# A change to a kernel

A Trainium2 kernel in raw Bass. Each change is traced through the code before it is run; then its result is given, and at the end why.

## The inputs

From the reference program:

~~~python
D_MODEL = 1024
BATCH = 1
SEQ = 256
DEPTH = 2
N_META = 16
BLOCK = 128
PAD = BLOCK - N_META
ROPE_THETA = 10000.0
NORM_EPS = 1e-6
MASK_VALUE = -1e30
MLA_HEADS = 8
MLA_Q_LORA = 256
MLA_KV_LORA = 128
MLA_NOPE = 64
MLA_ROPE = 32
MLA_V = 64
MLA_QK = MLA_NOPE + MLA_ROPE
SB_HEADS = 8
SB_HEAD_DIM = 64
DIFF_HEADS = 4
DIFF_HEAD_DIM = 64
DIFF_V_DIM = 2 * DIFF_HEAD_DIM
N_BRANCHES = 3
MLA_OUT = MLA_HEADS * MLA_V
SB_OUT = SB_HEADS * SB_HEAD_DIM
DIFF_QK = DIFF_HEADS * 2 * DIFF_HEAD_DIM
DIFF_OUT = DIFF_HEADS * DIFF_V_DIM
BRANCH_WIDTH = MLA_OUT + SB_OUT + DIFF_OUT
D_FF = 4 * D_MODEL
IN_SIZES = (MLA_Q_LORA, MLA_KV_LORA, MLA_ROPE,
            SB_OUT, SB_OUT, SB_OUT,
            DIFF_QK, DIFF_QK, DIFF_OUT,
            N_BRANCHES * D_MODEL)
IN_COLS = sum(IN_SIZES)
MOBA_HEAD_DIM = 128
MOBA_HEADS = D_MODEL // (2 * MOBA_HEAD_DIM)
MOBA_BLOCK = 256
MOBA_TOPK = 3
MOBA_QBLOCK = 32
GLA_DV = 128
GLA_HEADS = D_MODEL // (2 * GLA_DV)
GLA_DK = GLA_DV // 2
def setup_inputs(seed=0):
    out = dict(first_inputs(seed))
    for name, value in second_inputs(seed + 1).items():
        if name != "x":
            out[name + "_2"] = value
    return out
def setup_inputs(seed=0):
    import zlib
    import numpy as np
    out = dict(_drawn_inputs(seed))
    spreads = {}
    factors = {'mla_cq_norm_g': 8.0,
     'mla_ckv_norm_g': 6.136,
     'mla_q_norm_g': 8.0,
     'mla_k_norm_g': 7.693,
     'diff_q_norm_g': 3.447,
     'diff_k_norm_g': 3.57,
     'diff_out_norm_g': 3.11,
     'gate_b': 6.011,
     'rpe_bias_2': 10.772,
     'ev_gk_b_2': 8.0,
     'ev_norm_2': 27.923,
     'od_a_log_2': 3.989,
     'od_norm_2': 34.313}
    for name, (base, spread) in spreads.items():
        noise = np.random.default_rng([zlib.crc32(name.encode()), seed]).standard_normal(out[name].shape)
        drawn = base * np.exp(spread * noise) if base else spread * noise
        out[name] = __import__('jax').numpy.asarray(drawn.astype(out[name].dtype))
    for name, factor in factors.items():
        out[name] = (out[name] * factor).astype(out[name].dtype)
    return out
~~~

## The kernel

This version passes the check below. Parts that the changes do not touch are left out, as marked.

~~~python
import math
from contextlib import contextmanager
import numpy as np
import concourse.bass as bass
from concourse import mybir
F32 = mybir.dt.float32
ALU = mybir.AluOpType
ACT = mybir.ActivationFunctionType
AX = mybir.AxisListType.X
P = 128
D = 1024
DC = D // P
SEQ = 256
META = 16
T = META + SEQ
DEPTH = 2
# ... lines 17 to 26 left out
NE, TOPK, NG = 64, 6, 8
ROUTED_SCALE = 2.5
ALPHA = float((2 * DEPTH) ** 0.25)
CH = 64
WSLOT = 2048
BIG = 1e30
GROUP = 32
FOUR, HALVES, MOST = (0, 1, 2, 3), (0, 0, 1, 1), (0, 0, 0, 1)
BODY = (HALVES, FOUR, MOST, MOST, HALVES)
BODIES = 5
UNITS = 1 + len(BODY) * BODIES + 1
STATIC = 1 + len(BODY)
NOV = SEQ * TOPK // (GROUP + 1)
NU = UNITS + NOV // 2 + 2
RING = 12
OUTSIDE = 512
# ... lines 43 to 56 left out
def groups():
    n_first, n_most, n_half = 4, 2 * BODIES, 4 * BODIES
    ranks = {"first": iter(range(n_first)), 3: iter(range(n_first, n_first + n_most)),
# ... lines 60 to 69 left out
def shape_constants():
# ... lines 71 to 118 left out
    more = [(2 * u + g // 2, g % 2) for u in range(NU - UNITS) for g in range(4)]
# ... lines 120 to 125 left out
    at, out = 0, {}
# ... lines 127 to 147 left out
def dense_parts():
    def wide(name, index, c0, n, rows=D, step=256, r0=0):
        return [(name, index, r0, rows, c0 + s * step, step) for s in range(n)]
    parts = []
    for L in range(DEPTH):
        sb_qk, sb_v, dq, dk, dv, gate = [wide("w_in", L, c0, n) for c0, n in (
            (416, 4), (1440, 2), (1952, 2), (2464, 2), (2976, 2), (3488, 12))]
# ... lines 155 to 161 left out
        parts += wide("w_out", L, 0, 4) + wide("w_ff1", L, 0, 16)
        for i in range(4):
            parts += [("w_ff2", L, 1024 * s, 1024, 256 * i, 256) for s in range(4)]
    shared = [wide(f"sh_w_{n}_2", L, 0, 1) if n != "down" else wide("sh_w_down_2", L, 0, 1, 256, D)
              for L in range(DEPTH) for n in ("gate", "up", "down")]
# ... lines 167 to 177 stand in the diff
    out[:, 0:k * n] = w.reshape(k, P, n).transpose(1, 0, 2).reshape(P, k * n)
    return out
class Done:
    def __init__(self, nc, name, known):
        self.sem, self.n, self.known = nc.alloc_semaphore(name), 0, known.get(name, {})
        self.at, self.turns, self.loop = {}, {}, None
    def up(self, instruction, *what):
        instruction.then_inc(self.sem, 1)
        self.n += 1
        if what:
            self.at[what] = self.n
        return self.n
    def mark(self, *what):
        self.at[what] = self.n
    def of(self, *what):
        return self.known.get(what, 1)
# ... lines 194 to 198 left out
    def turns_of(self, *what):
        return self.known.get(("turns",) + what, 1)
# ... lines 201 to 213 left out
def take_turns(parts):
    while parts:
        parts = [p for p in parts if next(p, "end") != "end"]
def build(nc, io, out_ap, known):
    te, ve, ac, po, sp = nc.tensor, nc.vector, nc.scalar, nc.gpsimd, nc.sync
    sb = nc.alloc_sbuf_tensor
    PS = nc.alloc_psum_tensor("PS", [P, 8, 512], F32)
    CST, COLS, ROWS = sb("CST", [P, max(CONST_N, LATE + LATE_N)], F32), sb("COLS", [P, COL_N], F32), sb("ROWS", [P, ROW_N], F32)
    RTR, GKW, RPE = sb("RTR", [P, DEPTH, DC, NE], F32), sb("GKW", [16, 256], F32), sb("RPE", [32, 4], F32)
    NTI = sb("NTI", [P, DEPTH], mybir.dt.int32)
# ... lines 224 to 226 left out
    X, H = sb("X", [P, DC, T], F32), sb("H", [P, DC, T], F32)
# ... lines 228 to 233 left out
    AR = sb("AR", [P, ARENA_N], F32)
    WD, WM = sb("wdense", [P, 4, WSLOT], F32), sb("wmoe", [P, 6, WSLOT], F32)
# ... lines 236 to 238 left out
    dense = Ring(WD, 4, [nc.alloc_semaphore(f"dense_landed{s}") for s in range(4)])
# ... lines 240 to 244 left out
    EPOCHS = DEPTH + 1
    PES = [Done(nc, f"pe_done{e}", known) for e in range(EPOCHS)]
    VES = [Done(nc, f"ve_done{e}", known) for e in range(EPOCHS)]
# ... lines 248 to 258 left out
    def area(at, *dims):
        n = int(np.prod(dims))
        assert at + n <= ARENA_N, (at, n)
        return flat(AR[:, at:at + n], n, *dims[:-1])
    def cst(name, parts=P):
        a, w = CONST_AT[name]
        return CST[0:parts, a:a + w]
# ... lines 266 to 274 left out
    def ps(*what):
        return PS[:, bank_of.get(what, 0), :]
    ident, ones = cst("ident"), cst("ones")
    ONE = EPSC[:, 2:3]
    S = SEQ
# ... lines 280 to 343 left out
    E_LG, E_BC, E_KE, E_QE, E_KN = [area(14080 + 512 * j, 2, S) for j in range(5)]
    E_DL, E_KNT, E_OG = area(16640, 2, 4), area(16648, 2, S), area(17160, 4, S)
    E_ATM, E_STA = area(18184, 4, 2, CH), area(18696, 2, P)
    skew = nc.dram_tensor("skew", (P, 4, 512), F32, kind="Internal").ap()
# ... lines 348 to 373 left out
    ar = At()
    M_SC, M_SE, M_WT = ar.get(2, NE), ar.get(2, 72), ar.get(2, NE)
    M_G8, M_GS, M_GM = ar.get(2, 8, 8), ar.get(2, 12), ar.get(2, 8)
    M_M8, M_RP, M_Y = ar.get(2, 8), ar.get(2, 72), ar.get(2, D)
    M_SEL, M_WC = ar.get(2, NE), ar.get(2, 4, 2)
    M_HT, M_EX, M_XG, M_XT = ar.get(2, D), ar.get(2, 2, S), ar.get(DC, P), ar.get(D)
    M_PM, M_PWT, M_IW = ar.get(2, 4, GROUP), ar.get(2, P), ar.get(NU, 2)
    M_RKG, M_WTG = ar.get(2, 4 * NU), ar.get(2, 4 * NU)
    M_TURN, M_RKT, M_ONE = ar.get(2 * S), ar.get(S), ar.get(4 * UNITS)
    M_KEY, M_CMP, M_COL = ar.get(NE), ar.get(NE), ar.get(16)
    M_MORE, M_BELOW, M_RKO = ar.get(4 * (NU - UNITS)), ar.get(4 * (NU - UNITS)), ar.get(S)
    M_NT, M_EVEN, M_ABOVE = ar.get(2), ar.get(NU - UNITS), ar.get(4)
    M_IX = sb("IX", [P, 2], mybir.dt.uint32)
    M_NUM = ar.get(SEQ)
    tokens = [nc.dram_tensor(f"tokens{L}", (SEQ, D), F32, kind="Internal").ap() for L in range(DEPTH)]
    tokens_stored = [nc.alloc_semaphore(f"tokens_stored{L}") for L in range(DEPTH)]
    numbered = [nc.alloc_semaphore(f"numbered{L}") for L in range(DEPTH)]
    first_numbered = [nc.alloc_semaphore(f"first_numbered{L}") for L in range(DEPTH)]
# ... lines 392 to 398 stand in the diff
    def ring_slot(r, at):
        if r < 6:
            return WM[:, r]
        if r < 8:
            return AR[:, AHEAD + (r - 6) * WSLOT:AHEAD + (r - 5) * WSLOT]
# ... lines 404 to 408 left out
    BODY_LOADS = []
    for o, kind in enumerate(BODY):
        BODY_LOADS += gate_up_loads(o, kind) + down_loads(o - 1, BODY[o - 1])
    PER_BODY = len(BODY_LOADS)
    assert PER_BODY % RING == 0 and BODY[-1] == HALVES
    MORE_AT = 4 + PER_BODY * BODIES
    def place(which, u, x, more=False):
# ... lines 416 to 421 left out
    def weights_at(L, e):
        return [io["experts"][L, bass.ds(e, 1), which].rearrange("o p w -> (o p) w") for which in range(3)]
    @contextmanager
    def repeat(engine, done, n, *what):
        before = done.n
# ... lines 427 to 430 left out
        done.turns[what] = done.n - before
        if isinstance(n, int):
            done.n = before + n * done.turns[what]
    def tensor_program():
        PE, VE, AC = PES[0], VES[0], ACS[0]
        owed, turn, held = [[] for _ in range(8)], [0], []
        uses = [0]
        def reader(j):
            return (VE, AC)[j % 2]
        def mm(out, lhsT, rhs, start=True, stop=True):
            return te.matmul(out, lhsT, rhs, start=start, stop=stop, skip_group_check=True)
        def transposed(out, src):
            n = src.shape[0]
            return te.matmul(out, src, ident[0:n, 0:n], start=True, stop=True, is_transpose=True, skip_group_check=True)
        def bank(what, *readers):
            while turn[0] % 8 in held:
                turn[0] += 1
            b = turn[0] % 8
            turn[0] += 1
            for done, label in owed[b]:
                te.wait_ge(done.sem, done.of(*label))
            owed[b] = [(done, what) for done in readers]
            assert what not in bank_of, what
            bank_of[what] = b
            return PS[:, b, :]
        def take(k, w):
            n = uses[0]
            uses[0] += 1
            te.wait_ge(*dense.landed(n))
            return dense.slot(n, k, w)
        def used(n=None):
            dense_at[uses[0] - 1 if n is None else n] = (PES.index(PE), PE.n)
        def sum_k(out, lhs, rhs, more=True):
            for j, (a, b) in enumerate(zip(lhs, rhs)):
                m = mm(out, a, b, start=j == 0, stop=j == len(lhs) - 1)
            return m
# ... lines 467 to 469 left out
        def feature_steps(what, src, kc, width, n_slots, readers, fresh=None):
# ... lines 471 to 483 left out
        def token_steps(what, src, kc, tiles, n_slots, readers, step=256, leave=()):
# ... lines 485 to 504 left out
        def to_feature(what, TMt, groups, d, readers, leave=()):
# ... lines 506 to 572 left out
            gate = feature_steps(("gate", L), H[:, :, lo:T], DC, T - lo, 12, lambda j: AC if j < 2 else reader(j))
# ... lines 574 to 1047 left out
        def moe_layer(L):
            o = [bank(("router", L, t), AC) for t in range(2)]
            for k in range(DC):
                te.wait_ge(AC.sem, AC.of("moe h", L, k))
# ... lines 1052 to 1058 stand in the diff
                    o = bank(what, AC)
# ... lines 1060 to 1139 stand in the diff
                PE.up(m, *what)
            def spread(kind):
                if kind == HALVES:
                    return [(0, 2 * GROUP, 0), (2 * GROUP, 2 * GROUP, 1)]
# ... lines 1144 to 1152 left out
            def down(kind, slots, what):
# ... lines 1154 to 1168 left out
            def slots(u, more=False, extra=0):
                def slot(which, x):
                    n = place(which, (0 if which < 2 else -1) if more else (u if which < 2 else u - 1), x, more)
                    te.wait_ge(experts_landed[L][n % RING], 16 * (n // RING + 1) + extra)
                    return ring_slot(n % RING, free)
                return slot
            def unit(what, kind, last, slots, landings, at):
                PE.at[what + ("added before",)] = PE.n - 1
                te.wait_ge(AC.sem, at(AC, what + ("x1 read before",)))
                gate_up(kind, slots, what + ("gu",))
                if last:
# ... lines 1180 to 1185 stand in the diff
                    te.wait_ge(VE.sem, at(VE, what + ("ye", 0)))
                    add_up(0, what + ("added",))
                te.wait_ge(AC.sem, at(AC, what + ("x0",)))
                gather(1, what + ("x1",))
                te.wait_ge(VE.sem, at(VE, what + ("chosen",)))
                if last:
                    te.wait_ge(VE.sem, at(VE, what + ("ye", 1)))
                numbers(*what, "numbers")
# ... lines 1194 to 1205 stand in the diff
            with repeat(te, PE, BODIES - 1, "units", L) as i:
                for o in range(len(BODY)):
                    u = STATIC + o
                    unit(("units", L, o), unit_kind(u), unit_kind(u - 1), slots(u, extra=16 * PER_BODY // RING * i),
                         16 * (u + 2) + 16 * len(BODY) * i, lambda done, label: done.of(*label) + done.turns_of("units", L) * i)
            PE.mark("before more", L)
            turns = te.value_load(NTI[0:1, L:L + 1], min_val=1, max_val=1 + NOV // 2)
# ... lines 1213 to 1215 left out
            te.wait_ge(VE.sem, VE.of("before more", L) + VE.turns_of("more", L) * turns)
            te.wait_ge(AC.sem, AC.of("before more", L) + AC.turns_of("more", L) * turns)
            def last_slot(which, x):
                n = place(which, 0, x, True)
                te.wait_ge(experts_landed[L][n % RING], 16 * (n // RING + 1))
                return ring_slot(n % RING, free)
            return turns, lambda: down(HALVES, last_slot, ("last down", L))
        def moe_end(L, turns, last_down):
            te.wait_ge(VE.sem, VE.of("last weights", L))
            last_down()
            te.wait_ge(tokens_landed[L], 16 * (UNITS + 1) + 16 * turns)
            for q in range(2):
                te.wait_ge(VE.sem, VE.of("last ye", L, q))
# ... lines 1229 to 1246 left out
        for L in range(DEPTH):
# ... lines 1248 to 1250 left out
        turns, last_down = moe_layer(0)
        PE, VE, AC = PES[1], VES[1], ACS[1]
        moe_end(0, turns, last_down)
        odd_mixer()
        turns, last_down = moe_layer(1)
        PE, VE, AC = PES[2], VES[2], ACS[2]
        moe_end(1, turns, last_down)
    def vector_program():
        PE, VE, AC = PES[0], VES[0], ACS[0]
        def own():
            ve.wait_ge(VE.sem, VE.so_far())
        def copy(what, dst, src):
            ve.wait_ge(PE.sem, PE.of(*what))
            VE.up(ve.tensor_copy(dst, src), *what)
# ... lines 1265 to 1327 left out
            ve.wait_ge(PE.sem, PE.of(*what, "turned"))
# ... lines 1329 to 1396 left out
                        ve.wait_ge(PE.sem, PE.of("gate", L, c))
                        VE.up(ve.tensor_scalar(gates(c)[:, 0, lo:T], ps("gate", L, c)[:, 0:T - lo], col("gate_b", 24 * L + c), None, ALU.add),
                              "gate", L, c)
# ... lines 1400 to 1713 left out
        def odd_mixer():
# ... lines 1715 to 1832 left out
            def gated():
                yield
                for q in range(2):
                    hs = slice(4 * q, 4 * q + 4)
                    ve.wait_ge(AC.sem, AC.of("odd gate", "sigmoid", q))
                    VE.up(ve.tensor_tensor(O_GATE[:, hs, :], O_GATE[:, hs, :], O_KV[:, 8 + 4 * q:12 + 4 * q, :], ALU.mult), "odd gated", q)
                yield
            def chunks():
                decayed = odd_tiles(0)[1]
                for n, (t, u) in enumerate(CHUNKS):
# ... lines 1843 to 1853 left out
                    if n < 2:
                        t1, u1 = CHUNKS[n + 1]
                        last = odd_tiles(t1)[0].rearrange("q (h p) c -> q p h c", p=2)[:, :, :, CH * u1 + CH - 1:CH * u1 + CH]
# ... lines 1857 to 1879 left out
                          gated(), chunks(), out()))
            mix_out(L, "odd out")
            layer_norm("odd ln")
# ... lines 1883 to 1888 stand in the diff
            for t in range(2):
                for g in range(NG):
# ... lines 1891 to 1897 stand in the diff
            own()
            for t in range(2):
                VE.up(ve.max(M_M8[:, t, :], M_GS[:, t, :]))
# ... lines 1901 to 1906 left out
            VE.up(ve.tensor_tensor(se, se, M_GM.unsqueeze(3).broadcast_to([P, 2, NG, 8]), ALU.subtract))
            own()
            for t in range(2):
                VE.up(ve.max(M_M8[:, t, :], M_SE[:, t, :]))
# ... lines 1911 to 1920 stand in the diff
            own()
            VE.up(ve.tensor_scalar(sm, sm, 1e-20, None, ALU.add))
            own()
            VE.up(ve.reciprocal(sm, sm))
            own()
# ... lines 1926 to 1935 stand in the diff
            ve.wait_ge(PE.sem, PE.of("counts", L))
            VE.up(ve.scalar_tensor_tensor(KEYC, o[:, 0:1], float(NE), cst("key_col", NE), ALU.mult, ALU.add))
            VE.up(ve.scalar_tensor_tensor(M_KEY[0:NE], o[:, NE:2 * NE], float(NE), cst("key_row", NE), ALU.mult, ALU.add))
            VE.up(ve.tensor_copy(CNT, o[:, 0:1]))
            own()
            VE.up(ve.tensor_scalar(M_CMP[0:NE], M_KEY[0:NE], KEYC, None, ALU.is_gt))
            own()
# ... lines 1943 to 1995 stand in the diff
            VE.up(ve.tensor_copy(FROM, o[0:NE, 0:1]))
            VE.up(ve.tensor_scalar(M_EVEN, cst("more_entry")[:, 0:n:4], o[:, 1:2], None, ALU.is_lt))
            own()
            VE.up(ve.tensor_tensor(TO, FROM, XE, ALU.add))
# ... lines 2000 to 2009 left out
            VE.up(ve.tensor_copy(NTI[:, L:L + 1], M_NT[:, 1:2]), "turns", L)
            ve.wait_ge(PE.sem, PE.of("more groups", L))
# ... lines 2012 to 2014 left out
            VE.up(ve.tensor_copy(EIDI[:, 4 * UNITS:4 * NU], o[:, 4 * n:5 * n]), "entries", L)
# ... lines 2016 to 2018 left out
            def pair(what, p, before, at):
                VE.at[what + ("numbers before",)] = VE.n
                if before:
                    ve.wait_ge(PE.sem, at(PE, what + ("added before",)))
                    weights_turned(p - 1)
                choose(p + 2, *what, "chosen")
                ve.wait_ge(AC.sem, at(AC, what + ("sigmoid",)))
                VE.up(ve.tensor_tensor(M_HM, M_HM, PS[:, B_GU, 0:256], ALU.mult))
                own()
                VE.up(ve.tensor_tensor(M_HM, M_HM, PS[:, B_GU, 256:512], ALU.mult), *what, "hidden")
# ... lines 2029 to 2032 left out
                ve.wait_ge(PE.sem, at(PE, what + ("numbers",)))
# ... lines 2034 to 2043 left out
            turns = ve.value_load(NTI[0:1, L:L + 1], min_val=1, max_val=1 + NOV // 2)
            with repeat(ve, VE, turns, "more", L) as i:
                pair(("more", L), i + (UNITS - 1), True, lambda done, label: done.of(*label) + done.turns_of("more", L) * i)
            ve.wait_ge(PE.sem, PE.of("before more", L) + PE.turns_of("more", L) * turns)
            ve.wait_ge(AC.sem, AC.of("before more", L) + AC.turns_of("more", L) * turns)
# ... lines 2049 to 2071 left out
        for L in range(DEPTH):
            first_layer(L)
        VE.mark("even h")
        for L, q in ((0, 4), (1, 1), (1, 4)):
# ... lines 2076 to 2080 left out
        PE, VE, AC = PES[1], VES[1], ACS[1]
# ... lines 2082 to 2084 left out
        PE, VE, AC = PES[2], VES[2], ACS[2]
        moe_end(1, last_weights)
    def scalar_program():
        PE, VE, AC = PES[0], VES[0], ACS[0]
        Copy, Exp, Ln, Square, Abs, Sigmoid = ACT.Copy, ACT.Exp, ACT.Ln, ACT.Square, ACT.Abs, ACT.Sigmoid
        def own():
            if AC.n:
                ac.wait_ge(AC.sem, AC.so_far())
        def act(dst, src, f, bias=0.0, scale=1.0):
            return ac.activation(dst, src, f, bias=bias, scale=scale)
        def copy(what, dst, src):
            ac.wait_ge(PE.sem, PE.of(*what))
            AC.up(act(dst, src, Copy), *what)
# ... lines 2098 to 2117 left out
        def norm_rope(what, TMt, d, work, L, between=iter(())):
# ... lines 2119 to 2138 left out
            ac.wait_ge(PE.sem, PE.of(*what, "turned"))
# ... lines 2140 to 2178 left out
                        ac.wait_ge(PE.sem, PE.of("gate", L, c))
                        AC.up(act(gates(c)[:, 0, lo:T], ps("gate", L, c)[:, 0:T - lo], ACT.Identity, col("gate_b", 24 * L + c)), "gate", L, c)
# ... lines 2181 to 2368 left out
        def odd_mixer():
# ... lines 2370 to 2444 left out
            def gated():
                for t in range(2):
                    ac.wait_ge(PE.sem, PE.of("v turned", t, 1))
# ... lines 2448 to 2478 left out
        def moe_layer(L):
            ac.wait_ge(PE.sem, PE.of("router", L))
            for t in range(2):
                AC.up(act(M_SC[:, t, :], ps("router", L, t)[:, 0:NE], Sigmoid), "router", L, t)
            AC.mark("router", L)
# ... lines 2484 to 2497 stand in the diff
                AC.at[what + ("x1 read before",)] = AC.n - (0 if what == ("unit", L, 0) else 1)
                AC.at[what + ("turned before",)] = AC.n
                ac.wait_ge(PE.sem, at(PE, what + ("gu", 1)))
                AC.up(act(M_HM, PS[:, B_GU, 0:256], Sigmoid), *what, "sigmoid")
                x_half(0, what + ("x0",), at(PE, what + ("x0",)))
                x_half(1, what + ("x1",), at(PE, what + ("x1",)))
                ac.wait_ge(PE.sem, at(PE, what + ("hb",)))
                AC.up(act(M_HB, PS[:, B_D[0], 0:2 * P].rearrange("p (f s) -> p f s", f=2), Copy), *what, "hb")
            static = lambda done, label: done.of(*label)
            for u in range(STATIC):
                pair(("unit", L, u), static)
            with repeat(ac, AC, BODIES - 1, "units", L) as i:
                for o in range(len(BODY)):
                    pair(("units", L, o), lambda done, label: done.of(*label) + done.turns_of("units", L) * i)
            AC.mark("before more", L)
            ac.wait_ge(VE.sem, VE.of("turns", L))
            turns = ac.value_load(NTI[0:1, L:L + 1], min_val=1, max_val=1 + NOV // 2)
            with repeat(ac, AC, turns, "more", L) as i:
                pair(("more", L), lambda done, label: done.of(*label) + done.turns_of("more", L) * i)
            ac.wait_ge(PE.sem, PE.of("before more", L) + PE.turns_of("more", L) * turns)
            ac.wait_ge(VE.sem, VE.of("before more", L) + VE.turns_of("more", L) * turns)
# ... lines 2519 to 2528 left out
        ac.dma_start(CST[:, 0:2 * P], io["const"][:, 0:2 * P]).then_inc(ones_load, 16)
        ac.dma_start(COLS[:], io["cols"]).then_inc(cols_load, 16)
# ... lines 2531 to 2536 left out
        for L in range(DEPTH):
# ... lines 2538 to 2541 left out
        PE, VE, AC = PES[1], VES[1], ACS[1]
# ... lines 2543 to 2545 left out
        PE, VE, AC = PES[2], VES[2], ACS[2]
        moe_end(1)
    def gpsimd_program():
        PE, VE, AC = PES[0], VES[0], ACS[0]
        for L in range(DEPTH):
# ... lines 2551 to 2563 left out
        for h in range(4):
            for o, n, c0 in ((255, P, 0), (127, 2 * P, P)):
                src = bass.AP(tensor=skew.tensor, offset=512 * h + o, ap=[[4 * 512 - 1, P], [1, n]])
                po.dma_start(E_BIAS[:, h, c0:c0 + n], src).then_inc(skew_loaded, 16)
        def moe_layer(L):
            PE, VE, AC = PES[L], VES[L], ACS[L]
            for t in range(2):
                po.wait_ge(AC.sem, AC.of("ht", L, t, 1))
                po.dma_start(tokens[L][t * P:(t + 1) * P], M_HT[:, t, :]).then_inc(tokens_stored[L], 16)
            POS.up(po.memset(M_XT, 0.0), "tokens zeroed", L)
            po.wait_ge(POS.sem, POS.of("tokens zeroed", L))
            po.wait_ge(tokens_stored[L], 32)
            def fetch(column):
                po.indirect_dma_start(M_XT, None, tokens[L],
                                      bass.IndirectOffsetOnAxis(M_IX[:, column:column + 1], 0), bounds_check=SEQ - 1,
                                      oob_is_err=False).then_inc(tokens_landed[L], 16)
            def numbers_made():
                po.wait_ge(numbered[L], 1)
                po.sem_clear(numbered[L])
            po.wait_ge(first_numbered[L], 1)
            fetch(0)
            po.wait_ge(first_numbered[L], 2)
            po.wait_ge(PE.sem, PE.of("first x1", L))
            fetch(1)
            with po.Fori(0, UNITS - 1) as i:
                numbers_made()
                fetch(0)
            po.wait_ge(VE.sem, VE.of("turns", L))
            turns = po.value_load(NTI[0:1, L:L + 1], min_val=1, max_val=1 + NOV // 2)
            with po.Fori(0, turns) as i:
                numbers_made()
                fetch(0)
        for L in range(DEPTH):
            moe_layer(L)
    def sync_program():
# ... lines 2599 to 2611 left out
        def tables():
# ... lines 2613 to 2615 left out
            sp.dma_start(CST[:, 2 * P:CONST_N], io["const"][:, 2 * P:]).then_inc(table_loads, 16)
            sp.dma_start(ROWS[:], io["rows"].partition_broadcast(P)).then_inc(table_loads, 16)
            load(2)
            sp.dma_start(RTR[:], io["router"]).then_inc(later_loads, 16)
            sp.dma_start(GKW[:], io["ev_gk_w2_2"][0]).then_inc(later_loads, 16)
            sp.dma_start(RPE[:], io["rpe_bias_2"]).then_inc(later_loads, 16)
        def first_layer(L):
# ... lines 2623 to 2626 left out
            for i in range(4):
                load(4)
                if i == 0:
                    sp.wait_ge(VE.sem, VE.of("h2", L))
                    if L == DEPTH - 1:
                        sp.dma_start(CST[:, LATE:LATE + LATE_N], io["late"]).then_inc(later_loads, 16)
                else:
                    sp.wait_ge(VE.sem, VE.of("ff1 ada", L) + VE.turns_of("ff1", L) * (i - 1))
                ada_load(L, i, 0)
            for i in range(4):
                load(4)
                if i == 0:
                    sp.wait_ge(VE.sem, VE.of("ff1 ends", L))
                else:
                    sp.wait_ge(VE.sem, VE.of("ff2 ada", L, (i - 1) % 2) + VE.turns_of("ff2", L) * ((i - 1) // 2))
# ... lines 2642 to 2646 left out
        def moe_layer(L, count, mixer_ends):
            PE, VE = PES[L], VES[L]
            at = loads[0] + count - 4
            def fill(n, src):
                sp.dma_start(ring_slot(n % RING, at), src).then_inc(experts_landed[L][n % RING], 16)
            def entry(at):
                return sp.value_load(EIDI[0:1, bass.ds(at, 1)], min_val=0, max_val=NE - 1)
            def used(which, x, label):
                return PE.of(*label, *(("gu", which) if which < 2 else ("d", 1)))
            n = 0
            for which, u, x in gate_up_loads(0, HALVES) + gate_up_loads(1, HALVES)[0:2]:
                fill(n, weights(L, 2 * u + x)[which])
                n += 1
# ... lines 2660 to 2665 stand in the diff
                fill(n, weights(L, 2 * u + x)[which])
                n += 1
            sp.wait_ge(VE.sem, VE.of("by group", L))
            loads_of = gate_up_loads(0, HALVES) + [(which, 1 + o, x) for which, o, x in BODY_LOADS]
            while n < len(loads_of):
                which, u, x = loads_of[n]
                if n < RING:
                    epoch, use = dense_at.get(at + n - 8, (0, 1))
                    sp.wait_ge(PES[epoch].sem, use)
                else:
                    w0, u0, x0 = loads_of[n - RING]
                    sp.wait_ge(PE.sem, used(w0, x0, ("unit", L, u0 + (w0 == 2))))
# ... lines 2678 to 2682 left out
            per = PE.turns_of("units", L)
            with sp.Fori(0, BODIES - 1) as i:
                for j, (which, o, x) in enumerate(BODY_LOADS):
                    w0, o0, x0 = BODY_LOADS[(j - RING) % PER_BODY]
                    u = STATIC + o
                    src = weights_at(L, entry(i * (4 * len(BODY)) + (4 * u + unit_kind(u).index(x))))[which]
                    sp.wait_ge(PE.sem, used(w0, x0, ("units", L, o0 + (w0 == 2))) - (per if j < RING else 0) + per * i)
                    fill(n + j, src)
            n = MORE_AT
# ... lines 2692 to 2715 stand in the diff
        sp.wait_ge(stored, 16 * DC // 2)
    tensor_program()
    vector_program()
# ... lines 2719 to 2721 left out
    counts = {done.sem.name: {**done.at, **{("turns",) + what: n for what, n in done.turns.items()}}
# ... lines 2723 to 2727 left out
def kernel(**inputs):
# ... lines 2729 to 2747 left out
    def program(known):
        nc = bacc.Bacc("TRN2", target_bir_lowering=False, num_devices=1)
        io = {n: nc.dram_tensor("in_" + n, a.shape, mybir.dt.from_np(a.dtype), kind="ExternalInput").ap()
# ... lines 2751 to 2758 left out
~~~

## The check

Each version is built for the chip and then run in the instruction-level simulator with its race detector on. The run must end, and the outputs must be finite and agree with the reference within bounds. A version can fail by a data race, a semaphore race, a deadlock, NaN or inf, wrong values, a read of memory that it has not written, or a refusal by the build. The simulator fills memory that was never written with NaN and refuses most reads of bytes that still belong to an earlier tile.

## Change 1, to the kernel above

~~~diff
--- before.py
+++ after.py
@@ -167,11 +167,12 @@
     parts += [wide("ev_w_in_2", 0, 3072, 1, step=16)[0]]
     ev = wide("ev_w_in_2", 0, 0, 12)
     parts += [ev[j] for j in (6, 7, 0, 1, 8, 9, 2, 3, 10, 11, 4, 5)] + wide("ev_w_out_2", 0, 0, 4)
-    parts += shared[0] + shared[1] + shared[2]
+    parts += shared[0] + shared[1]
     parts += wide("od_w_in_2", 0, 4096, 1, step=16) + wide("od_w_in_2", 0, 0, 16) + wide("od_w_out_2", 0, 0, 4)
-    parts += shared[3] + shared[4] + shared[5]
-    return parts
+    parts += shared[3] + shared[4]
+    return parts + shared[2] + shared[5]
 DENSE = dense_parts()
+SHARED_DOWN = len(DENSE) - DEPTH
 def slot_of(w):
     k, n = w.shape[0] // P, w.shape[1]
     out = np.zeros((P, WSLOT), w.dtype)
@@ -392,7 +393,9 @@
     tokens_landed = [nc.alloc_semaphore(f"tokens_landed{L}") for L in range(DEPTH)]
     M_HB, M_YE, M_HM = ar.get(2, P), ar.get(2, 512), ar.get(256)
     AHEAD = ARENA_N - 2 * WSLOT
-    assert ar.at <= AHEAD, ar.at
+    SHD = area(AHEAD - WSLOT, 2, D)
+    shared_down_landed = nc.alloc_semaphore("shared_down_landed")
+    assert ar.at <= AHEAD - WSLOT, ar.at
     B_GU, B_X, B_D = 4, 5, (6, 7)
     def weights(L, e):
         return [io["experts"][L, e, which] for which in range(3)]
@@ -1052,7 +1055,12 @@
                 for t in range(2):
                     m = mm(o[t][:, 0:NE], H[:, k, t * P:(t + 1) * P], RTR[:, L, k, :], start=k == 0, stop=k == DC - 1)
             PE.up(m, "router", L)
-            held.extend((4, 5))
+            def settle(*banks):
+                for b in banks:
+                    for done, label in owed[b]:
+                        te.wait_ge(done.sem, done.of(*label))
+                    owed[b] = []
+            held.extend((0, 1))
             for t in range(2):
                 for q in range(2):
                     what = ("ht", L, t, q)
@@ -1060,80 +1068,65 @@
                     for c in range(4):
                         m = transposed(o[:, c * P:(c + 1) * P], H[:, 4 * q + c, t * P:(t + 1) * P])
                     PE.up(m, *what)
-            for bk in (4, 5):
-                for done, label in owed[bk]:
-                    te.wait_ge(done.sem, done.of(*label))
-                owed[bk] = []
-            def shared_half(slot, bk, f):
-                return sum_k(PS[:, bk, f * S:(f + 1) * S], [slot[:, k, f * P:(f + 1) * P] for k in range(DC)], [H[:, k, 0:S] for k in range(DC)])
-            slot = take(DC, 256)
-            for f in range(2):
-                m = shared_half(slot, 4, f)
-            PE.up(m, "shared gate up", L, 4)
-            used()
-            te.wait_ge(VE.sem, VE.of("weights", L))
+            settle(0, 1)
+            def shared_part(slot, b, f, k0, k1):
+                for k in range(k0, k1):
+                    m = mm(PS[:, b, f * S:(f + 1) * S], slot[:, k, f * P:(f + 1) * P], H[:, k, 0:S], start=k == 0, stop=k == DC - 1)
+                return m
+            def by_group(o, at, lhs, rhs):
+                for t in range(2):
+                    m = mm(o[:, at + t * rhs.shape[1]:at + (t + 1) * rhs.shape[1]], lhs[0:NE, t * P:(t + 1) * P], rhs)
+                return m
+            def numbers(*label):
+                for t in range(2):
+                    for g in range(4):
+                        m = mm(PS[GROUP * g:GROUP * (g + 1), B_D[1], 0:2], M_PM[:, t, g, :], M_WC[:, t, g, :], start=t == 0, stop=t == 1)
+                PE.up(m, *label)
+            gate = take(DC, 256)
+            shared_part(gate, 0, 0, 0, DC)
+            te.wait_ge(VE.sem, VE.of("selected", L))
             before = cst("before")
             o = bank(("counts", L), VE)
             for t in range(2):
                 mm(o[0:NE, 0:1], M_SEL[:, t, :], ones[:, 0:1], start=t == 0, stop=t == 1)
             for t in range(2):
-                mm(o[0:NE, NE:2 * NE], ones[:, 0:NE], M_SEL[:, t, :], start=t == 0, stop=t == 1)
-            mm(o[0:NE, P:2 * P], M_SEL[:, 0, :], before)
-            mm(o[0:NE, 2 * P:3 * P], M_SEL[:, 0, :], ones, stop=False)
-            PE.up(mm(o[0:NE, 2 * P:3 * P], M_SEL[:, 1, :], before, start=False), "counts", L)
+                m = mm(o[0:NE, NE:2 * NE], ones[:, 0:NE], M_SEL[:, t, :], start=t == 0, stop=t == 1)
+            PE.up(m, "counts", L)
             o = bank(("turned", L), AC)
-            for j, src in enumerate((M_SEL, M_WT)):
-                for t in range(2):
-                    m = transposed(o[0:NE, j * S + t * P:j * S + (t + 1) * P], src[:, t, :])
+            for t in range(2):
+                m = transposed(o[0:NE, t * P:(t + 1) * P], M_SEL[:, t, :])
             PE.up(m, "turned", L)
-            slot = take(DC, 256)
-            shared_half(slot, 5, 0)
-            def by_group(o, at, lhs, rhs):
-                for t in range(2):
-                    m = mm(o[:, at + t * rhs.shape[1]:at + (t + 1) * rhs.shape[1]], lhs[0:NE, t * P:(t + 1) * P], rhs)
-                return m
+            o = bank(("ranks", L), VE)
+            mm(o[0:NE, 0:P], M_SEL[:, 0, :], before)
+            mm(o[0:NE, P:2 * P], M_SEL[:, 0, :], ones, stop=False)
+            PE.up(mm(o[0:NE, P:2 * P], M_SEL[:, 1, :], before, start=False), "ranks", L)
+            te.wait_ge(VE.sem, VE.of("weights", L))
+            o = bank(("weights turned", L), AC)
+            for t in range(2):
+                m = transposed(o[0:NE, t * P:(t + 1) * P], M_WT[:, t, :])
+            PE.up(m, "weights turned", L)
+            shared_part(gate, 0, 1, 0, 2)
             index = cst("index", NE).broadcast_to([NE, P])
             te.wait_ge(VE.sem, VE.of("sorted", L))
-            te.wait_ge(AC.sem, AC.of("turned", L))
             o = bank(("by group", L), VE)
             by_group(o, 0, M_RKT, M_ONE[0:NE])
             PE.up(mm(o[:, 8 * UNITS:12 * UNITS], index, M_ONE[0:NE]), "by group", L)
+            te.wait_ge(AC.sem, AC.of("weights turned", L))
             o = bank(("group weights", L), AC)
             PE.up(by_group(o, 0, M_TURN[:, S:2 * S], M_ONE[0:NE]), "group weights", L)
-            PE.up(shared_half(slot, 5, 1), "shared gate up", L, 5)
-            used()
-            held.clear()
-            for b in range(8):
-                for done, label in owed[b]:
-                    te.wait_ge(done.sem, done.of(*label))
-                owed[b] = []
-            def numbers(*label):
-                for t in range(2):
-                    for g in range(4):
-                        m = mm(PS[GROUP * g:GROUP * (g + 1), B_D[1], 0:2], M_PM[:, t, g, :], M_WC[:, t, g, :], start=t == 0, stop=t == 1)
-                PE.up(m, *label)
+            shared_part(gate, 0, 1, 2, 6)
+            settle(B_D[1])
             te.wait_ge(VE.sem, VE.of("chosen 0", L))
             numbers("numbers 0", L)
-            te.wait_ge(VE.sem, VE.of("excess", L))
-            o = PS[:, B_D[0], :]
-            mm(o[0:NE, 0:1], before[0:NE, 0:NE], M_COL[0:NE, 4:5])
-            PE.up(mm(o[:, 1:2], ones[0:NE, :], M_COL[0:NE, 4:5]), "excess", L)
-            te.wait_ge(VE.sem, VE.of("shared hidden", L))
-            slot = take(2, D)
-            for q in range(2):
-                for t in range(2):
-                    m = sum_k(PS[:, 2 * t + q, :], [M_EX[:, 1, k, t * P:(t + 1) * P] for k in range(2)],
-                              [slot[:, k, 512 * q:512 * q + 512] for k in range(2)])
-            PE.up(m, "shared down", L)
+            PE.up(shared_part(gate, 0, 1, 6, DC), "shared gate", L)
             used()
-            free = uses[0] - 4
+            up = take(DC, 256)
+            shared_part(up, 1, 0, 0, 4)
+            settle(B_D[0])
             te.wait_ge(VE.sem, VE.of("chosen 1", L))
             numbers("numbers 1", L)
-            te.wait_ge(VE.sem, VE.of("more groups", L))
-            n = M_MORE.shape[1]
-            by_group(o, 0, M_RKO, M_MORE[0:NE])
-            by_group(o, 2 * n, M_TURN[:, S:2 * S], M_MORE[0:NE])
-            PE.up(mm(o[:, 4 * n:5 * n], index, M_MORE[0:NE]), "more groups", L)
+            shared_part(up, 1, 0, 4, DC)
+            shared_part(up, 1, 1, 0, 4)
             def gather(half, what):
                 for c in range(4):
                     m = transposed(PS[:, B_X, c * P:(c + 1) * P], M_XT[:, (4 * half + c) * P:(4 * half + c + 1) * P])
@@ -1180,6 +1173,8 @@
                     te.wait_ge(AC.sem, at(AC, what + ("turned before",)))
                     te.wait_ge(VE.sem, at(VE, what + ("numbers before",)))
                     down(last, slots, what + ("d",))
+                else:
+                    shared_down()
                 te.wait_ge(tokens_landed[L], landings)
                 gather(0, what + ("x0",))
                 if last:
@@ -1194,12 +1189,35 @@
                 if last:
                     add_up(1, what + ("added",))
                 te.wait_ge(VE.sem, at(VE, what + ("hidden",)))
+                if not last:
+                    te.wait_ge(VE.sem, VE.of("entries", L))
                 turn_hidden(what + ("hb",))
+            settle(B_X)
             te.wait_ge(tokens_landed[L], 16)
             gather(0, ("first x0", L))
+            PE.up(shared_part(up, 1, 1, 4, DC), "shared up", L)
+            used()
+            free = uses[0] - 4
             te.wait_ge(AC.sem, AC.of("first x0", L))
             gather(1, ("first x1", L))
-            te.wait_ge(VE.sem, VE.of("entries", L))
+            te.wait_ge(VE.sem, VE.of("excess", L))
+            mm(PS[0:NE, B_D[0], 0:1], before[0:NE, 0:NE], M_COL[0:NE, 4:5])
+            PE.up(mm(PS[:, B_D[0], 1:2], ones[0:NE, :], M_COL[0:NE, 4:5]), "excess", L)
+            held.clear()
+            settle(*range(8))
+            def shared_down():
+                te.wait_ge(VE.sem, VE.of("more groups", L))
+                o, n = PS[:, B_D[0], :], M_MORE.shape[1]
+                by_group(o, 0, M_RKO, M_MORE[0:NE])
+                by_group(o, 2 * n, M_TURN[:, S:2 * S], M_MORE[0:NE])
+                PE.up(mm(o[:, 4 * n:5 * n], index, M_MORE[0:NE]), "more groups", L)
+                te.wait_ge(VE.sem, VE.of("shared hidden", L))
+                te.wait_ge(shared_down_landed, 16 * (L + 1))
+                for q in range(2):
+                    for t in range(2):
+                        m = sum_k(PS[:, 2 * t + q, :], [M_EX[:, 1, k, t * P:(t + 1) * P] for k in range(2)],
+                                  [SHD[:, k, 512 * q:512 * q + 512] for k in range(2)])
+                PE.up(m, "shared down", L)
             static = lambda done, label: done.of(*label)
             for u in range(STATIC):
                 unit(("unit", L, u), unit_kind(u), unit_kind(u - 1) if u else None, slots(u), 16 * (u + 2), static)
@@ -1883,6 +1901,10 @@
             scaled_and_shifted("mix", 1, "moe h", 1)
         def moe_layer(L):
             rb = row("moe_router_b_2", NE * L, NE * L + NE)
+            VE.up(ve.tensor_scalar(M_NUM, cst("iota"), -float(OUTSIDE), None, ALU.add))
+            for t in range(2):
+                VE.up(ve.tensor_copy(M_WC[:, t, :, 0], cst("token")[:, t:t + 1].broadcast_to([P, 4])))
+            VE.up(ve.memset(M_GS[:, :, 8:12], BIG))
             ve.wait_ge(AC.sem, AC.of("router", L))
             VE.up(ve.tensor_tensor(M_SE[:, :, 0:NE], M_SC, rb.unsqueeze(1).broadcast_to([P, 2, NE]), ALU.add))
             own()
@@ -1891,7 +1913,6 @@
                     VE.up(ve.max(M_G8[:, t, g, :], M_SE[:, t, 8 * g:8 * g + 8]))
             own()
             VE.up(ve.tensor_tensor(M_GS[:, :, 0:8], M_G8[:, :, :, 0], M_G8[:, :, :, 1], ALU.add))
-            VE.up(ve.memset(M_GS[:, :, 8:12], BIG))
             VE.up(ve.memset(M_SE[:, :, NE:72], -3e38))
             own()
             VE.up(ve.memset(M_SE[:, :, NE:NE + 2], 3e38))
@@ -1911,10 +1932,9 @@
                 own()
                 VE.up(ve.match_replace(M_RP[:, t, :], M_M8[:, t, :], M_SE[:, t, :], -3e38))
             own()
-            VE.up(ve.tensor_scalar(M_WT, M_RP[:, :, 0:NE], -2e38, None, ALU.is_lt))
-            VE.up(ve.tensor_scalar(M_SEL, M_RP[:, :, 0:NE], -2e38, None, ALU.is_lt))
-            own()
-            VE.up(ve.tensor_tensor(M_WT, M_WT, M_SC, ALU.mult))
+            VE.up(ve.tensor_scalar(M_SEL, M_RP[:, :, 0:NE], -2e38, None, ALU.is_lt), "selected", L)
+            own()
+            VE.up(ve.tensor_tensor(M_WT, M_SEL, M_SC, ALU.mult))
             sm = M_M8[:, :, 0:1]
             own()
             VE.up(ve.tensor_reduce(sm, M_WT, AX, ALU.add))
@@ -1926,10 +1946,6 @@
             VE.up(ve.tensor_scalar(sm, sm, ROUTED_SCALE, None, ALU.mult))
             own()
             VE.up(ve.tensor_tensor(M_WT, M_WT, sm.broadcast_to([P, 2, NE]), ALU.mult), "weights", L)
-            VE.up(ve.memset(M_WTG, 0.0), "groups cleared", L)
-            VE.up(ve.tensor_scalar(M_NUM, cst("iota"), -float(OUTSIDE), None, ALU.add))
-            for t in range(2):
-                VE.up(ve.tensor_copy(M_WC[:, t, :, 0], cst("token")[:, t:t + 1].broadcast_to([P, 4])))
             KEYC, RANK, CNT, PAST, XE, FROM, TO, OFF = [M_COL[0:NE, j:j + 1] for j in range(8)]
             A, B = [M_COL[0:NE, 8 + j:9 + j] for j in range(2)]
             o = ps("counts", L)[0:NE]
@@ -1943,53 +1959,53 @@
             VE.up(ve.tensor_reduce(RANK, M_CMP[0:NE], AX, ALU.add))
             own()
             VE.up(ve.tensor_scalar(M_ONE[0:NE], cst("rank_of", NE), RANK, None, ALU.is_equal))
+            ve.wait_ge(PE.sem, PE.of("ranks", L))
             ve.wait_ge(AC.sem, AC.of("turned", L))
-            VE.up(ve.scalar_tensor_tensor(M_RKT[0:NE], o[:, P:3 * P], 1.0, M_TURN[0:NE, 0:S], ALU.add, ALU.mult), "counts", L)
+            VE.up(ve.scalar_tensor_tensor(M_RKT[0:NE], ps("ranks", L)[0:NE, 0:S], 1.0, M_TURN[0:NE, 0:S], ALU.add, ALU.mult), "ranks", L)
             VE.mark("sorted", L)
-            n_first, n_most, n_half = 4, 2 * BODIES, 4 * BODIES
-            VE.up(ve.tensor_scalar(A, RANK, float(n_first + n_most + n_half), float(GROUP), ALU.is_lt, ALU.mult))
-            VE.up(ve.tensor_scalar(B, RANK, float(n_first + n_most), float(GROUP), ALU.is_lt, ALU.mult))
-            VE.up(ve.tensor_scalar(PAST, RANK, float(n_first), float(GROUP), ALU.is_lt, ALU.mult))
-            own()
-            VE.up(ve.tensor_tensor(A, A, B, ALU.add))
-            own()
-            VE.up(ve.tensor_tensor(OFF, A, PAST, ALU.subtract))
-            own()
-            VE.up(ve.tensor_tensor(PAST, CNT, OFF, ALU.subtract))
-            own()
-            VE.up(ve.tensor_scalar(M_ABOVE[0:NE], cst("above", NE), PAST, None, ALU.is_lt))
-            own()
-            VE.up(ve.tensor_reduce(XE, M_ABOVE[0:NE], AX, ALU.add), "excess", L)
+            def choose(p, *label):
+                VE.up(ve.tensor_tensor(M_PM, cst("iota")[:, 0:GROUP].unsqueeze(1).unsqueeze(1).broadcast_to([P, 2, 4, GROUP]),
+                                       M_RKG[:, :, bass.ds(p * 4, 4)].unsqueeze(3).broadcast_to([P, 2, 4, GROUP]), ALU.is_equal))
+                VE.up(ve.tensor_copy(M_WC[:, :, :, 1], M_WTG[:, :, bass.ds(p * 4, 4)]), *label)
+            def numbers(p, column, made, *label):
+                o = PS[:, B_D[1], 0:2]
+                ve.tensor_scalar(M_IX[:, column:column + 1], o[:, 0:1], float(OUTSIDE), None, ALU.add).then_inc(made, 1)
+                VE.up(ve.tensor_copy(M_IW[:, bass.ds(p, 1), :], o), *label)
             o = ps("by group", L)
             n = 4 * UNITS
             ve.wait_ge(PE.sem, PE.of("by group", L))
             VE.up(ve.tensor_tensor(M_RKG[:, :, 0:n], o[:, 0:2 * n].rearrange("p (t g) -> p t g", t=2),
                                    cst("base")[:, 0:n].unsqueeze(1).broadcast_to([P, 2, n]), ALU.subtract))
+            own()
+            ve.wait_ge(AC.sem, AC.of("group weights", L))
+            choose(0, "chosen 0", L)
             VE.up(ve.tensor_copy(EIDI[:, 0:n], o[:, 2 * n:3 * n]), "by group", L)
-            def choose(p, *label):
-                VE.up(ve.tensor_copy(M_WC[:, :, :, 1], M_WTG[:, :, bass.ds(p * 4, 4)]))
-                VE.up(ve.tensor_tensor(M_PM, cst("iota")[:, 0:GROUP].unsqueeze(1).unsqueeze(1).broadcast_to([P, 2, 4, GROUP]),
-                                       M_RKG[:, :, bass.ds(p * 4, 4)].unsqueeze(3).broadcast_to([P, 2, 4, GROUP]), ALU.is_equal), *label)
-            def numbers(p, column, made, *label):
-                o = PS[:, B_D[1], 0:2]
-                ve.tensor_scalar(M_IX[:, column:column + 1], o[:, 0:1], float(OUTSIDE), None, ALU.add).then_inc(made, 1)
-                VE.up(ve.tensor_copy(M_IW[:, bass.ds(p, 1), :], o), *label)
-            ve.wait_ge(AC.sem, AC.of("group weights", L))
-            own()
-            choose(0, "chosen 0", L)
-            ex, hb = M_EX[:, 0], M_EX[:, 1]
-            gp = PS[:, 4, :].rearrange("p (f s) -> p f s", f=2)
-            up = PS[:, 5, :].rearrange("p (f s) -> p f s", f=2)
-            ve.wait_ge(AC.sem, AC.of("shared sigmoid", L))
-            VE.up(ve.tensor_tensor(ex, ex, gp, ALU.mult))
-            own()
-            ve.wait_ge(PE.sem, PE.of("shared gate up", L, 5))
-            VE.up(ve.tensor_tensor(hb, ex, up, ALU.mult), "shared hidden", L)
             ve.wait_ge(PE.sem, PE.of("numbers 0", L))
             numbers(0, 0, first_numbered[L], "numbers 0", L)
             choose(1, "chosen 1", L)
+            n_first, n_most, n_half = 4, 2 * BODIES, 4 * BODIES
+            VE.up(ve.tensor_scalar(A, RANK, float(n_first + n_most + n_half), float(GROUP), ALU.is_lt, ALU.mult))
+            VE.up(ve.tensor_scalar(B, RANK, float(n_first + n_most), float(GROUP), ALU.is_lt, ALU.mult))
+            VE.up(ve.tensor_scalar(PAST, RANK, float(n_first), float(GROUP), ALU.is_lt, ALU.mult))
+            own()
+            VE.up(ve.tensor_tensor(A, A, B, ALU.add))
+            own()
+            VE.up(ve.tensor_tensor(OFF, A, PAST, ALU.subtract))
             ve.wait_ge(PE.sem, PE.of("numbers 1", L))
             numbers(1, 1, first_numbered[L], "numbers 1", L)
+            VE.up(ve.tensor_tensor(PAST, CNT, OFF, ALU.subtract))
+            own()
+            VE.up(ve.tensor_scalar(M_ABOVE[0:NE], cst("above", NE), PAST, None, ALU.is_lt))
+            own()
+            VE.up(ve.tensor_reduce(XE, M_ABOVE[0:NE], AX, ALU.add), "excess", L)
+            ex, hb = M_EX[:, 0], M_EX[:, 1]
+            gp = PS[:, 0, :].rearrange("p (f s) -> p f s", f=2)
+            up = PS[:, 1, :].rearrange("p (f s) -> p f s", f=2)
+            ve.wait_ge(AC.sem, AC.of("shared sigmoid", L))
+            VE.up(ve.tensor_tensor(ex, ex, gp, ALU.mult))
+            own()
+            ve.wait_ge(PE.sem, PE.of("shared up", L))
+            VE.up(ve.tensor_tensor(hb, ex, up, ALU.mult), "shared hidden", L)
             o = PS[:, B_D[0], :]
             n = 4 * (NU - UNITS)
             ve.wait_ge(PE.sem, PE.of("excess", L))
@@ -2484,14 +2500,14 @@
             for t in range(2):
                 for q in range(2):
                     copy(("ht", L, t, q), M_HT[:, t, 512 * q:512 * q + 512], ps("ht", L, t, q))
-            copy(("turned", L), M_TURN[0:NE], ps("turned", L)[0:NE])
-            ac.wait_ge(PE.sem, PE.of("shared gate up", L, 4))
-            AC.up(act(M_EX[:, 0], PS[:, 4, :].rearrange("p (f s) -> p f s", f=2), Sigmoid), "shared sigmoid", L)
-            ac.wait_ge(VE.sem, VE.of("groups cleared", L))
+            copy(("turned", L), M_TURN[0:NE, 0:S], ps("turned", L)[0:NE, 0:S])
+            copy(("weights turned", L), M_TURN[0:NE, S:2 * S], ps("weights turned", L)[0:NE, 0:S])
             copy(("group weights", L), M_WTG[:, :, 0:4 * UNITS], ps("group weights", L)[:, 0:8 * UNITS].rearrange("p (t g) -> p t g", t=2))
             def x_half(half, label, count):
                 ac.wait_ge(PE.sem, count)
                 AC.up(act(M_XG[:, 4 * half:4 * half + 4, :], PS[:, B_X, :].rearrange("p (c s) -> p c s", c=4), Copy), *label)
+            ac.wait_ge(PE.sem, PE.of("shared gate", L))
+            AC.up(act(M_EX[:, 0], PS[:, 0, :].rearrange("p (f s) -> p f s", f=2), Sigmoid), "shared sigmoid", L)
             x_half(0, ("first x0", L), PE.of("first x0", L))
             x_half(1, ("first x1", L), PE.of("first x1", L))
             def pair(what, at):
@@ -2660,6 +2676,8 @@
             load(count)
             mixer_ends()
             for which, u, x in gate_up_loads(1, HALVES)[2:] + down_loads(0, HALVES):
+                if n == 8:
+                    sp.dma_start(SHD.rearrange("p k w -> p (k w)"), io["dense"][SHARED_DOWN + L]).then_inc(shared_down_landed, 16)
                 if n >= 8:
                     epoch, use = dense_at.get(at + n - 8, (0, 1))
                     sp.wait_ge(PES[epoch].sem, use)
@@ -2692,24 +2710,27 @@
             per = PE.turns_of("more", L)
             sp.wait_ge(VE.sem, VE.of("entries", L))
             turns = sp.value_load(NTI[0:1, L:L + 1], min_val=1, max_val=1 + NOV // 2)
+            before = [used(w0, x0, ("units", L, o0 + (w0 == 2))) + PE.turns_of("units", L) * (BODIES - 2) for w0, o0, x0 in BODY_LOADS[-RING:]]
             with sp.Fori(0, turns) as i:
                 for j, (which, u, x) in enumerate(gate_up_loads(UNITS - 1, HALVES) + down_loads(UNITS - 2, HALVES)):
                     src = weights_at(L, entry(i * 4 + (4 * u + 2 * x)))[which]
-                    sp.wait_ge(PE.sem, used(which, x, ("more", L)) - per + per * i)
+                    sp.wait_ge(PE.sem, before[j] + per * i + (i >= 1) * max(0, used(which, x, ("more", L)) - per - before[j]))
                     fill(n + j, src)
             for x in range(2):
-                fill(n + 6 + x, weights_at(L, entry(turns * 4 + (4 * (UNITS - 2) + 2 * x)))[2])
+                src = weights_at(L, entry(turns * 4 + (4 * (UNITS - 2) + 2 * x)))[2]
+                sp.wait_ge(PE.sem, before[6 + x])
+                fill(n + 6 + x, src)
             sp.wait_ge(PE.sem, PE.of("more", L, "d", 1) - per + per * turns)
         for L in range(DEPTH):
             first_layer(L)
         even_mixer()
         sp.wait_ge(VES[0].sem, VES[0].of("modulations"))
-        moe_layer(0, 7, lambda: sp.wait_ge(VES[0].sem, VES[0].of("even mix")))
+        moe_layer(0, 6, lambda: sp.wait_ge(VES[0].sem, VES[0].of("even mix")))
         load(2)
         sp.wait_ge(PES[1].sem, PES[1].of("last down", 0, 1))
         odd_mixer()
         sp.wait_ge(PES[1].sem, PES[1].of("odd o", 1, 1, 1))
-        moe_layer(1, 3, lambda: None)
+        moe_layer(1, 2, lambda: None)
         for c in range(0, DC, 2):
             sp.wait_ge(ACS[2].sem, ACS[2].of("finished", c + 1))
             sp.dma_start(out_ap[:, c:c + 2, :], X2[:, c:c + 2, :]).then_inc(stored, 16)
~~~

### Trace

1. Hunks in order.
- `dense_parts`: the shared down weights move to the end. `SHARED_DOWN = len(DENSE) - DEPTH`.
- Allocation: `SHD` takes 2048 words below `AHEAD`. New semaphore `shared_down_landed`.
- PE router and shared part: held banks become 0 and 1. `settle`, split accumulation, new banks "ranks" and "weights turned", and the shared gate and up interleaved with the numbers.
- PE `unit`: `shared_down` runs when `last` is None, and "entries" is waited before `turn_hidden`.
- VE: `M_NUM`, `M_WC` and `M_GS` are written earlier. The `M_WTG` memset goes. "selected" and "ranks" labels arrive. The excess arithmetic on `M_COL` is spread around `numbers(1, ...)`.
- AC: two turned copies, and the sigmoid reads bank 0.
- SP: `SHD` load at `n == 8`, new waits in the "more" loop, counts 7 to 6 and 3 to 2.

2. Dense order. `shared` is gate0, up0, down0, gate1, up1, down1, so `shared[2]` and `shared[5]` are the downs and sit at `SHARED_DOWN + L`. Each layer takes one dense slot fewer, and `moe_layer(0, 6, ...)` and `moe_layer(1, 2, ...)` load one fewer. PE's `free = uses[0] - 4` and SP's `at = loads[0] + count - 4` still name the same four slots. Consistent.

3. Does `SHD` fit? With `ar` from 0, the lengths give 728 through `M_RP`, 2776 through `M_Y`, 4968 through `M_HT`, 8040 through `M_XT` and 8552 through `M_PWT`. UNITS is 27, NOV is 46 and NU is 52. `M_IW` ends at 8656, `M_WTG` at 9488, `M_RKT` at 10256, `M_COL` at 10508, `M_RKO` at 10964 and `M_NUM` at 11251. `M_HB`, `M_YE` and `M_HM` add 256 + 1024 + 256, ending at 12787. `E_STA` ends at 18952, so ARENA_N is at least 18952 and `AHEAD - WSLOT` at least 12808. The assert holds by 21 words or more.

4. `SHD` hazards. SP writes it after `mixer_ends()`, beside the ring fills of the neighbouring `AHEAD` area. PE reads after `te.wait_ge(shared_down_landed, 16 * (L + 1))`. Layer 1 loads only after "last down" of layer 0, so each wait has one meeting increment. The odd mixer's areas under `SHD` are in left-out lines, so they cannot be judged.

5. PSUM banks 0 and 1. `settle(0, 1)` runs before the gate's first matmul. The f=1 group starts after f=0 is complete. The Trainium skill's PSUM page says a first matmul clears the written bits of the bank and not its data, so finished f=0 sums survive. AC waits "shared gate", VE reads bank 1 after "shared up", and `shared_down` overwrites banks 0 to 3 only after "shared hidden". Closed.

6. The "counts" bank. `bank(("counts", L), VE)` leaves an owed label, but VE no longer labels anything `"counts"`. `of` returns 1 for a missing label, so that wait is empty. Does PE reuse the bank too early? Six banks are free (2 to 7), and counts, turned, ranks, weights turned, by group and group weights take all six. By group waits "sorted", which follows all VE reads of the counts bank. Any reuse comes after that. Harmless.

7. `M_WTG` without its memset. The first 4 × 27 columns come from the "group weights" copy before `choose(0)`. Columns beyond are needed where `M_RKG`'s are, and `M_RKG` had no memset either. The lines filling them are left out; nothing printed shows a gap.

8. Possible cycle through `settle(B_D[1])`. Bank 7 may owe VE "by group", the `EIDI` copy. VE issues that after "chosen 0" and before waiting "numbers 0". PE then proceeds through numbers 0, numbers 1, first x0, shared up and first x1. VE's "excess" needs only numbers 1, and "shared hidden" needs the sigmoid and "shared up". "more groups" is issued in unit 0 after `gate_up`, which needs AC's first x1. No cycle.

9. SP "more" waits. `BODY_LOADS[-RING:][j]` is the load twelve before `MORE_AT + j`. The last units trip adds `BODIES - 2` turns, correctly. For i ≥ 1 the target is the larger of two counts plus `per * i`. Whether `(i >= 1) * n` lowers is not shown.

10. VE excess arithmetic on `M_COL`. The new order is: write A, B, PAST; `own()`; `A + B`; `own()`; `OFF = A - PAST`; `ve.wait_ge(PE.sem, PE.of("numbers 1", L))`; `numbers(1, 1, ...)`; `PAST = CNT - OFF`. The former `own()` between the write and read of `OFF` is gone. Does the PE wait stand in? PE's "numbers 1" waits VE "chosen 1", which was issued before A, B, PAST and OFF. With "chosen 1" at count c, the A, B, PAST, A+B and OFF writes are c+1 to c+5, and nothing PE waited for reaches c+5.

11. Does `numbers` hold a wait? Its body is a `tensor_scalar` into `M_IX` that increments `first_numbered` and a `tensor_copy` into `M_IW`. Neither waits on VE's semaphore. The next `own()` follows the PAST write, after the read. So `OFF` is read without a completion wait in both layers.

12. Does the engine's queue order cover it? The Trainium skill's Vector engine page says the pipeline drain does not make a same-engine read after write safe, though one intervening op removed the stale read on the chip. Two ops intervene here, so the value would probably be right. A detector that follows semaphores has no edge from c+5, and every printed dependent chain nearby carries `own()`.

13. Weighing. Steps 2 to 9 close or rest on left-out lines. The unordered write and read of `OFF` holds on every schedule, in each layer. The forecast is a data race on `M_COL`, with the intervening instructions the main reason for doubt.

Verdict before the run: it fails with a data race (chance of passing: 35 in 100).

### Result

The version failed with a data race.

~~~text
RaceCondition: Single-core race (core 0)
READ(AR) without proper synchronization with prior op WRITE(AR) which is DVE instruction #1174, but this READ is only synchronized with DVE instructions through #1173.
Prior Instruction I-11235 : DVE TensorTensor wait:S[ve_done0]>=1172 out=[dt.float32@AR_set+10499:[[19608, 64], [1, 1]]] in=[dt.float32@AR_set+10500:[[19608, 64], [1, 1]], dt.float32@AR_set+10495:[[19608, 64], [1, 1]]] op=AluOpType.subtract  update:S[ve_done0]++1
Current Instruction I-11239 : DVE TensorTensor out=[dt.float32@AR_set+10495:[[19608, 64], [1, 1]]] in=[dt.float32@AR_set+10494:[[19608, 64], [1, 1]], dt.float32@AR_set+10499:[[19608, 64], [1, 1]]] op=AluOpType.subtract  update:S[ve_done0]++1
~~~

## Trying a fix

Steps 10 to 12 found it. The prior write at AR 10499 is `OFF`, column 7 of `M_COL`, DVE #1174. The current instruction reads it with `CNT` (10494) to write `PAST` (10495), ordered only through #1173. An `own()` directly before that read supplies the missing edge.

~~~diff
--- before.py
+++ after.py
@@ -1994,4 +1994,5 @@
             ve.wait_ge(PE.sem, PE.of("numbers 1", L))
             numbers(1, 1, first_numbered[L], "numbers 1", L)
+            own()
             VE.up(ve.tensor_tensor(PAST, CNT, OFF, ALU.subtract))
             own()
~~~

The added wait covers every earlier counted VE write, `OFF` included, so the reported pair is ordered in both layers. It waits only on work already issued, so it adds no cycle, and it changes no label or increment. The other printed dependent chains keep their waits. The main risk is a later fault hidden so far: the `SHD` load over odd mixer areas, or the register arithmetic in SP's "more" loop. Chance of passing: 72 in 100.

The patched version passed the check.

The run confirms that the missing order on `OFF` was the only fault this check found. The two hidden risks named in the forecast did not appear. It proves nothing about a chip, where the patched version was not run. The patch cures the fault and keeps the whole change. Its `own()` also waits for the `M_IW` copy in `numbers(1, 1, ...)`, which an `own()` placed before `numbers` would leave out.

## Why change 1 failed

The deciding rule comes from the message: a read needs to be synchronized with the write (by a wait or an explicit drain), on the same engine too. Before the change, an `own()` between the two subtractions supplied it.

A chip would likely be unharmed (not run). The Trainium skill's Vector engine page says the drain does not protect such a read, but that one intervening op removed the stale result in its measurement; two stand here.

The trace in hindsight. Steps 10 and 11 decided it, and both hold. The message's wait for 1172 before the `OFF` write fits c = 1168 in step 10, which makes `OFF`'s own update count 1173; the #1174 is the message's instruction number. Step 3's sum puts `M_COL` at words 10492 to 10507, which agrees with the message. The row length 19608 puts `AHEAD - WSLOT` at 13464, 677 words above 12787, where the step could claim only 21. Steps 4 and 7 rested on left-out lines, and step 9 left open how `(i >= 1) * n` lowers; the patched version's pass settles them for this check. Step 12's remark about the chip stays not run.

To carry over. When independent work and another engine's wait replace a same-engine wait between a write and its read, check that the new wait's chain reaches that write's own increment or one on a later compute instruction of the same engine.
